# Moving the low-part weight splits and the second norm's low part from the GpSimd engine to the Vector engine for the second half of the block

A Trainium2 kernel in raw Bass, reviewed for correctness before it was run.

## The reference

~~~python
import math
import jax, jax.numpy as jnp
from jax import lax
import numpy as np
D_MODEL = 2048
BATCH = 1
SEQ = 256
DEPTH = 1
N_META = 16
GRID_W = 64
ROW_WIN = 8
COL_WIN = 16
NA_HEAD_DIM = 64
NA_WIDTH = D_MODEL // 2
NA_HEADS = NA_WIDTH // NA_HEAD_DIM
SSM_WIDTH = D_MODEL // 2
SSM_GROUP = 16
SSM_GROUPS = SSM_WIDTH // SSM_GROUP
SSM_STATE = 64
DT_MIN = 1e-3
DT_MAX = 1e-1
D_FF = ((8 * D_MODEL // 3 + 255) // 256) * 256
CONV_W = 3
RMS_EPS = 1e-6
IN_SPLITS = [NA_WIDTH, 2 * NA_WIDTH, 3 * NA_WIDTH, 3 * NA_WIDTH + SSM_WIDTH,
             3 * NA_WIDTH + SSM_WIDTH + D_MODEL]
IN_COLS = 3 * NA_WIDTH + SSM_WIDTH + 2 * D_MODEL
kernel_name = "hybrid_natten_s5_convffn_encoder"
def rms_norm(x, g):
    xf = x.astype(jnp.float32)
    y = xf * lax.rsqrt(jnp.mean(xf * xf, axis=-1, keepdims=True) + RMS_EPS)
    return (y * g.astype(jnp.float32)).astype(x.dtype)
def neighbourhood_attention(q, k, v, rpb):
    b, L, h, dh = q.shape
    rows = (L - N_META) // GRID_W
    kr = min(ROW_WIN, rows)
    scale = dh ** -0.5
    qm, km, vm = q[:, :N_META], k[:, :N_META], v[:, :N_META]
    qg = q[:, N_META:].reshape(b, rows, GRID_W, h, dh)
    kg = k[:, N_META:].reshape(b, rows, GRID_W, h, dh)
    vg = v[:, N_META:].reshape(b, rows, GRID_W, h, dh)
    s_m = jnp.einsum('bqhd,bkhd->bhqk', qm, km).astype(jnp.float32) * scale
    p_m = jax.nn.softmax(s_m, axis=-1).astype(v.dtype)
    o_m = jnp.einsum('bhqk,bkhd->bqhd', p_m, vm)
    r_idx = jnp.arange(rows)
    row_start = jnp.clip(r_idx - kr // 2, 0, rows - kr)
    dr = row_start[:, None] + jnp.arange(kr)[None] - r_idx[:, None] + (ROW_WIN - 1)
    c_idx = jnp.arange(GRID_W)
    col_start = jnp.clip(c_idx - COL_WIN // 2, 0, GRID_W - COL_WIN)
    col_keys = col_start[:, None] + jnp.arange(COL_WIN)[None]
    dc = col_keys - c_idx[:, None] + (COL_WIN - 1)
    def row_block(args):
        q_r, r0, dr_r = args
        k_rows = lax.dynamic_slice_in_dim(kg, r0, kr, axis=1)
        v_rows = lax.dynamic_slice_in_dim(vg, r0, kr, axis=1)
        k_win = k_rows[:, :, col_keys]
        v_win = v_rows[:, :, col_keys]
        bias = rpb[:, dr_r[:, None, None], dc[None]]
        s_loc = (jnp.einsum('bchd,bicjhd->bhcij', q_r, k_win).astype(jnp.float32) * scale
                 + jnp.transpose(bias, (0, 2, 1, 3))[None].astype(jnp.float32))
        s_loc = s_loc.reshape(b, h, GRID_W, kr * COL_WIN)
        s_meta = jnp.einsum('bchd,bmhd->bhcm', q_r, km).astype(jnp.float32) * scale
        p = jax.nn.softmax(jnp.concatenate([s_loc, s_meta], axis=-1), axis=-1).astype(v.dtype)
        p_loc = p[..., :kr * COL_WIN].reshape(b, h, GRID_W, kr, COL_WIN)
        p_meta = p[..., kr * COL_WIN:]
        return (jnp.einsum('bhcij,bicjhd->bchd', p_loc, v_win)
                + jnp.einsum('bhcm,bmhd->bchd', p_meta, vm))
    o_g = lax.map(row_block, (jnp.moveaxis(qg, 1, 0), row_start, dr))
    o_g = jnp.moveaxis(o_g, 0, 1).reshape(b, rows * GRID_W, h, dh)
    return jnp.concatenate([o_m, o_g], axis=1)
def _ssm_combine(left, right):
    a_l, b_l = left
    a_r, b_r = right
    return a_r * a_l, a_r * b_l + b_r
def s5_direction(u, lam_re, lam_im, log_step, b_re, b_im, c_re, c_im, reverse):
    f32 = jnp.float32
    lam = lax.complex(lam_re.astype(f32), lam_im.astype(f32))
    step = jnp.exp(log_step.astype(f32))[:, None]
    lam_bar = jnp.exp(lam * step)
    b_mat = lax.complex(b_re.astype(f32), b_im.astype(f32))
    b_bar = ((lam_bar - 1.0) / lam)[..., None] * b_mat
    bu = jnp.einsum('blgc,gnc->blgn', u.astype(jnp.complex64), b_bar)
    a = jnp.broadcast_to(lam_bar, bu.shape)
    _, states = lax.associative_scan(_ssm_combine, (a, bu), axis=1, reverse=reverse)
    c_mat = lax.complex(c_re.astype(f32), c_im.astype(f32))
    return jnp.real(jnp.einsum('blgn,gcn->blgc', states, c_mat))
def s5_branch(u, lam_re, lam_im, log_step, b_re, b_im, c_re, c_im, d_skip, w_glu):
    b, L, _ = u.shape
    ug = u.astype(jnp.float32).reshape(b, L, SSM_GROUPS, SSM_GROUP)
    y = (s5_direction(ug, lam_re[0], lam_im[0], log_step[0], b_re[0], b_im[0], c_re[0], c_im[0], False)
         + s5_direction(ug, lam_re[1], lam_im[1], log_step[1], b_re[1], b_im[1], c_re[1], c_im[1], True)
         + ug * d_skip.astype(jnp.float32).reshape(SSM_GROUPS, SSM_GROUP))
    y = jax.nn.gelu(y.reshape(b, L, SSM_WIDTH).astype(u.dtype))
    return y * jax.nn.sigmoid(y @ w_glu)
def conv_gated_ffn(h, w_up, conv_w, conv_b, w_down):
    a, g = jnp.split(h @ w_up, 2, axis=-1)
    ap = jnp.pad(a, ((0, 0), (1, 1), (0, 0)))
    a = ap[:, :-2] * conv_w[0] + ap[:, 1:-1] * conv_w[1] + ap[:, 2:] * conv_w[2] + conv_b
    return (jax.nn.gelu(a) * g) @ w_down
def setup_inputs(seed: int = 0) -> dict:
    key = jax.random.key(seed)
    ks = jax.random.split(key, 24)
    f32 = jnp.float32
    G, N, C = SSM_GROUPS, SSM_STATE, SSM_GROUP
    def nrm(k, shape, scale):
        return jax.random.normal(k, shape, f32) * scale
    n_idx = jnp.arange(N, dtype=f32)
    lam_re = -0.5 + 0.01 * jax.random.normal(ks[5], (DEPTH, 2, G, N), f32)
    lam_im = math.pi * n_idx + 0.01 * jax.random.normal(ks[6], (DEPTH, 2, G, N), f32)
    log_step = jax.random.uniform(ks[7], (DEPTH, 2, G), f32, math.log(DT_MIN), math.log(DT_MAX))
    b_scale = (2.0 * C) ** -0.5
    c_scale = (2.0 * N) ** -0.5
    return {
        "x": nrm(ks[0], (BATCH, SEQ, D_MODEL), 1.0),
        "meta_tokens": nrm(ks[1], (N_META, D_MODEL), 1.0),
        "norm1_g": 1.0 + nrm(ks[2], (DEPTH, D_MODEL), 0.02),
        "w_in": nrm(ks[3], (DEPTH, D_MODEL, IN_COLS), D_MODEL ** -0.5),
        "na_rpb": nrm(ks[4], (DEPTH, NA_HEADS, 2 * ROW_WIN - 1, 2 * COL_WIN - 1), 0.02),
        "ssm_lam_re": lam_re,
        "ssm_lam_im": lam_im,
        "ssm_log_step": log_step,
        "ssm_b_re": nrm(ks[8], (DEPTH, 2, G, N, C), b_scale),
        "ssm_b_im": nrm(ks[9], (DEPTH, 2, G, N, C), b_scale),
        "ssm_c_re": nrm(ks[10], (DEPTH, 2, G, C, N), c_scale),
        "ssm_c_im": nrm(ks[11], (DEPTH, 2, G, C, N), c_scale),
        "ssm_d": nrm(ks[12], (DEPTH, SSM_WIDTH), 1.0),
        "w_glu": nrm(ks[13], (DEPTH, SSM_WIDTH, SSM_WIDTH), SSM_WIDTH ** -0.5),
        "w_proj_na": nrm(ks[14], (DEPTH, NA_WIDTH, D_MODEL), NA_WIDTH ** -0.5),
        "w_proj_ssm": nrm(ks[15], (DEPTH, SSM_WIDTH, D_MODEL), SSM_WIDTH ** -0.5),
        "w_out": nrm(ks[16], (DEPTH, D_MODEL, D_MODEL), D_MODEL ** -0.5),
        "norm2_g": 1.0 + nrm(ks[17], (DEPTH, D_MODEL), 0.02),
        "w_up": nrm(ks[18], (DEPTH, D_MODEL, 2 * D_FF), D_MODEL ** -0.5),
        "conv_w": nrm(ks[19], (DEPTH, CONV_W, D_FF), CONV_W ** -0.5),
        "conv_b": nrm(ks[20], (DEPTH, D_FF), 0.01),
        "w_down": nrm(ks[21], (DEPTH, D_FF, D_MODEL), D_FF ** -0.5),
        "final_g": 1.0 + nrm(ks[22], (D_MODEL,), 0.02),
    }
def reference(x, meta_tokens, norm1_g, w_in, na_rpb, ssm_lam_re, ssm_lam_im, ssm_log_step,
              ssm_b_re, ssm_b_im, ssm_c_re, ssm_c_im, ssm_d, w_glu, w_proj_na, w_proj_ssm,
              w_out, norm2_g, w_up, conv_w, conv_b, w_down, final_g):
    b = x.shape[0]
    meta = jnp.broadcast_to(meta_tokens.astype(x.dtype)[None], (b, N_META, D_MODEL))
    h = jnp.concatenate([meta, x], axis=1)
    L = h.shape[1]
    for l in range(DEPTH):
        hn = rms_norm(h, norm1_g[l])
        q, k, v, u, g_na, g_ssm = jnp.split(hn @ w_in[l], IN_SPLITS, axis=-1)
        q = q.reshape(b, L, NA_HEADS, NA_HEAD_DIM)
        k = k.reshape(b, L, NA_HEADS, NA_HEAD_DIM)
        v = v.reshape(b, L, NA_HEADS, NA_HEAD_DIM)
        y_na = neighbourhood_attention(q, k, v, na_rpb[l]).reshape(b, L, NA_WIDTH) @ w_proj_na[l]
        y_ssm = s5_branch(u, ssm_lam_re[l], ssm_lam_im[l], ssm_log_step[l], ssm_b_re[l],
                          ssm_b_im[l], ssm_c_re[l], ssm_c_im[l], ssm_d[l], w_glu[l]) @ w_proj_ssm[l]
        mixed = jax.nn.sigmoid(g_na) * y_na + jax.nn.sigmoid(g_ssm) * y_ssm
        h = h + mixed @ w_out[l]
        h = h + conv_gated_ffn(rms_norm(h, norm2_g[l]), w_up[l], conv_w[l], conv_b[l], w_down[l])
    h = rms_norm(h, final_g)
    return h[:, N_META:]
_drawn_inputs = setup_inputs
def setup_inputs(seed=0):
    import zlib
    import numpy as np
    out = dict(_drawn_inputs(seed))
    spreads = {}
    factors = {'norm1_g': 8.0,
     'na_rpb': 23.808,
     'ssm_lam_re': 64.0,
     'ssm_lam_im': 27.286,
     'ssm_log_step': 25.911,
     'ssm_b_re': 39.76,
     'ssm_b_im': 39.432,
     'ssm_c_re': 39.392,
     'ssm_c_im': 39.568,
     'norm2_g': 3.647,
     'conv_b': 23.946,
     'final_g': 7.971}
    for name, (base, spread) in spreads.items():
        noise = np.random.default_rng([zlib.crc32(name.encode()), seed]).standard_normal(out[name].shape)
        drawn = base * np.exp(spread * noise) if base else spread * noise
        out[name] = __import__('jax').numpy.asarray(drawn.astype(out[name].dtype))
    for name, factor in factors.items():
        out[name] = (out[name] * factor).astype(out[name].dtype)
    return out
~~~

## The kernel before

This version passed the check below.

Parts that the change does not touch are left out, as marked.

~~~python
import math
from contextlib import ExitStack
import numpy as np
import concourse.bass as bass
from concourse import mybir
D_MODEL = 2048
SEQ = 256
N_META = 16
GRID_W = 64
ROW_WIN = 8
COL_WIN = 16
DH = 64
HEADS = (D_MODEL // 2) // DH
HALF = D_MODEL // 2
GROUP = 16
GROUPS = HALF // GROUP
STATE = 64
D_FF = ((8 * D_MODEL // 3 + 255) // 256) * 256
EPS = 1e-6
SEED = 4
DIRS = 2
P = 128
L = N_META + SEQ
LIVE = N_META - 2
NL = L - LIVE
KT = D_MODEL // P
KH = HALF // P
FT = D_FF // P
DEPTH = 4
UNIT = 1024
CB = 256
UKT = UNIT // CB
G_SCAN = 6
G_SSM = 2
G_ATT = 2 * KT // 2 - G_SCAN - G_SSM
CHUNK = 4
NCH = L // CHUNK
PAIRS = GROUPS // 2
SCAN_STEPS = 6
WSLOTS = 4
GSLOTS = 4
PB = P // (2 * GROUP)
PPU = PAIRS // (4 * G_SSM)
GRID_ROWS = SEQ // GRID_W
SCALE = DH ** -0.5
MASKED = -1e30
PADW = 2 * GRID_W - 1
RPB_COLS = 2 * COL_WIN - 1
QROWS = P // GRID_W
DROWS = 2 * GRID_ROWS - 1
EWIN = GRID_ROWS + QROWS * (SEQ // P - 1)
TWO_PI_HI = 6.28125
TWO_PI_MID = 0.0019350051879882812
TWO_PI_LO = 2 * math.pi - TWO_PI_HI - TWO_PI_MID
ROUND = 1.5 * 2 ** 23
PI_BELOW = 3.1415925
def encoder_block(nc, x, meta, norm1_g, w_in, rpb, lam_re, lam_im, log_step, b_re, b_im, c_re, c_im,
                  ssm_d, w_glu, w_proj_na, w_proj_ssm, w_out, norm2_g, w_up, conv_w, conv_b, w_down,
                  final_g, out):
    F = mybir.dt.float32
    R = mybir.dt.float32r
    ACT = mybir.ActivationFunctionType
    ALU = mybir.AluOpType
    AX = mybir.AxisListType
    ds = bass.ds
    q_d = nc.dram_tensor("q_scratch", [KH, P, NL], F, kind="Internal").ap()
    k_d = nc.dram_tensor("k_scratch", [KH, P, L], F, kind="Internal").ap()
    v_d = nc.dram_tensor("v_scratch", [L, HALF], F, kind="Internal").ap()
    xT_d = nc.dram_tensor("xT_scratch", [P, KT * L], F, kind="Internal").ap()
    pad_d = nc.dram_tensor("rpb_scratch", [HEADS * DROWS, PADW], F, kind="Internal").ap()
    skew_d = nc.dram_tensor("skew_scratch", [GRID_W, HEADS * DROWS, GRID_W], F, kind="Internal").ap()
    ctx = ExitStack()
    with ctx:
        def sem(name):
            return ctx.enter_context(nc.semaphore(name))
# ... lines 76 to 103 left out
        X = at("scan_states", 0, [P, NCH + 1, 2 * DIRS, PAIRS])
# ... lines 105 to 112 left out
        U = at("u_chunks", o_u, [P, PAIRS, NCH])
# ... lines 114 to 119 left out
        BB = at("b_bar", o_p, [P, DIRS * PAIRS, 3, GROUP])
        CC = at("c_slots", o_p + 12288, [P, DIRS * PAIRS, 3, GROUP])
# ... lines 122 to 144 left out
        WT = at("w_tr", o_g + 8192, [P, 2, 2 * DIRS, P])
# ... lines 146 to 156 left out
        S = at("scores", o_a + 13472, [P, 2, 2, L])
        PT = at("probs_t", o_a + 17824, [P, 2, 2 * SEQ])
# ... lines 159 to 176 left out
        ps = ctx.enter_context(nc.psum_tensor("ps", [P, 8, 512], F))
# ... lines 178 to 280 left out
        U_U, U_V, U_K, U_Q, U_G = 0, 16, 32, 48, 64
        U_GLU = U_G + 64
        U_PROJ = U_GLU + 8
        U_OUT = U_PROJ + 32
        U_UP = U_OUT + 32
        U_DOWN = U_UP + 4 * FT
        U_END = U_DOWN + 2 * FT
        ITERS_IN = 2
# ... lines 289 to 293 left out
        def _(sp):
            for h in range(2):
# ... lines 296 to 299 left out
                sp.dma_start(xtok[0:N_META, 2, cs], x[0, 2 * P - N_META:SEQ, cs]).then_inc(s_x[h], 16)
            def load(base_u, k, src):
                if isinstance(base_u, int) and base_u + k < DEPTH:
                    pass
# ... lines 304 to 306 left out
                if len(src.shape) == 3:
                    dst = dst.rearrange("p (t c) -> p t c", t=src.shape[1])
                sp.dma_start(dst, src).then_inc(s_raw[k % DEPTH], 16)
            def load_in(first, col0, i, units=range(8)):
                for k in units:
                    load(first + 8 * i, k, kblock(w_in[0], i * (2 * CB) + (col0 + (k // 4) * CB), k % 4))
            load_in(U_U, 3 * HALF, 0, range(DEPTH))
            sp.wait_ge(s_xt, KT)
            sp.dma_start(xT_d, x0T[:, :, :].rearrange("p k t -> p (k t)")).then_inc(s_spill, 16)
            load_in(U_U, 3 * HALF, 0, range(DEPTH, 8))
            with sp.Fori(1, ITERS_IN) as i:
# ... lines 318 to 353 left out
        def hi_unit(act, base_u, k):
# ... lines 355 to 357 left out
            act.activation(slot(whi, k), slot(raw, k), ACT.Copy).then_inc(s_hi, 1)
        def lo_unit(pool, base_u, k):
            pool.wait_ge(s_hi, base_u + (k + 1))
            pool.tensor_tensor(slot(wlo, k), slot(raw, k), slot(whi, k).bitcast(F), ALU.subtract).then_inc(s_lo, 1)
        def split_loop(eng, unit, first, iters, per):
            with eng.Fori(0, iters) as i:
                for k in range(per):
                    unit(eng, (first + DEPTH) + per * i, k)
        def norm_lo(pool, which, n):
            with pool.Fori(0, KT // DEPTH) as i:
                for k in range(DEPTH):
                    pool.wait_ge(s_nh, DEPTH * i + (KT * which + k + 1))
                    pool.tensor_tensor(hnl[:, ds(DEPTH * i + k, 1), 0:n].rearrange("p k n -> p (k n)"), tr[:, k, 0:n],
                                       hnh[:, ds(DEPTH * i + k, 1), 0:n].rearrange("p k n -> p (k n)").bitcast(F),
                                       ALU.subtract).then_inc(s_nl, 1)
        def matrices(eng, dst, powers, tab, first, second, pair, sl, d, t1, t2):
            n = powers.shape[3]
# ... lines 375 to 400 left out
        def _(pool):
# ... lines 402 to 423 left out
            for k in range(DEPTH - 1):
                lo_unit(pool, 0, k)
            norm_lo(pool, 0, L)
            lo_unit(pool, 0, DEPTH - 1)
            pool.dma_start(pad_d, padt[:, 0:PADW]).then_inc(s_pad1, 16)
            pool.wait_ge(s_pad1, 16)
            pool.dma_start(pad_d[:, GRID_W - COL_WIN:GRID_W - COL_WIN + RPB_COLS].rearrange("(h d) c -> h d c", h=HEADS),
                           rpb[0, :, ROW_WIN - GRID_ROWS:ROW_WIN - GRID_ROWS + DROWS, :]).then_inc(s_pad2, 16)
            split_loop(pool, lo_unit, U_U, ITERS_IN, 8)
            split_loop(pool, lo_unit, U_V, ITERS_IN - 1, 8)
            def w_bwd(p, k):
                pool.wait_ge(s_wtp, p + (k - WSLOTS + 2 + SEED))
# ... lines 436 to 442 left out
            for k in range(8):
                if k in (3, 5):
                    w_bwd(0, k - 3)
                lo_unit(pool, U_K - 8 + DEPTH, k)
            with pool.Fori(0, ITERS_IN - 1) as i:
                for k in range(8):
# ... lines 449 to 451 left out
            pool.wait_ge(s_lo, U_Q + DEPTH)
            split_loop(pool, lo_unit, U_Q, ITERS_IN, 8)
            split_loop(pool, lo_unit, U_G, G_SCAN // 2 - 1, 8)
            def g_bwd(p, k):
                pool.wait_ge(s_yps, p + (k - GSLOTS + 2 + SEED))
                g_make(pool, p + k, k % GSLOTS, 1, t1p, t2p).then_inc(s_gp, 2)
                pool.drain()
            pool.wait_ge(s_kst, 16 * 16)
            pool.wait_ge(s_vst, 16 * 8)
            pool.memset(Gn[:, :, :, :, :], 0.0).then_inc(s_bz, 1)
            pool.drain()
            for k in range(0, GSLOTS, 2):
                g_bwd(0, k)
                for n in range(4):
                    lo_unit(pool, U_G + 4 * G_SCAN - 8 + DEPTH, 2 * k + n)
            with pool.Fori(0, G_SSM - 1) as i:
                for k in range(4):
                    for n in range(0, PPU, 2):
                        g_bwd(4 * PPU * i, PPU * k + n + GSLOTS)
            for k in range(3):
                for n in range(0, PPU, 2):
                    g_bwd(PAIRS - 4 * PPU, PPU * k + n + GSLOTS)
            pool.wait_ge(s_lo, U_G + 4 * (G_SCAN + G_SSM) + DEPTH)
            with pool.Fori(0, HEADS // 4) as i:
                for k in range(4):
                    if k % 2 == 0:
                        for hh in range(2):
                            pool.wait_ge(s_bl[k + hh], 32 * i + 32)
                            pool.tensor_tensor(bi[:, k + hh, :, :], bi[:, k + hh, :, :],
                                               mask[:, :].unsqueeze(1).to_broadcast([P, EWIN, GRID_W]), ALU.add)\
                                .then_inc(s_bm, 1)
                    lo_unit(pool, (U_G + DEPTH + 4 * (G_SCAN + G_SSM)) + 8 * i, 2 * k)
                    lo_unit(pool, (U_G + DEPTH + 4 * (G_SCAN + G_SSM)) + 8 * i, 2 * k + 1)
            for k in range(8):
                lo_unit(pool, U_GLU + DEPTH, k)
            split_loop(pool, lo_unit, U_PROJ, 4, 8)
            split_loop(pool, lo_unit, U_OUT, 4, 8)
            norm_lo(pool, 1, NL)
            split_loop(pool, lo_unit, U_UP, FT // 4, 16)
            split_loop(pool, lo_unit, U_DOWN, FT // 2 - 1, 4)
        @block.scalar
        def _(act):
            for seeded in (s_ptsb, s_g, s_ge, s_u, s_kev, s_vtd, s_vcp, s_wts, s_tm, s_ysa):
                act.sem_inc(seeded, SEED)
            for n, g in enumerate((norm1_g[0], norm2_g[0])):
                act.dma_start(grow[n * KT:(n + 1) * KT, :], g.rearrange("(k p) -> k p", p=P)).then_inc(s_gain, 16)
            def squares(src, tile, t, ring, k, lo, n):
                act.wait_ge(s_sq_used, t + (SEED - ring.shape[1]))
                act.activation(ring[:, k, 0:n], src[:, ds(tile, 1), lo:lo + n].rearrange("p k n -> p (k n)"),
                               ACT.Square).then_inc(s_sq, 1)
            def norm_root(which, n):
                act.wait_ge(s_var, which + 1)
                act.activation(rstd[:, 0:n], rstd[:, 0:n], ACT.Sqrt).then_inc(s_sd, 1)
            def norm_hi(which, n):
                with act.Fori(0, KT // DEPTH) as i:
                    for k in range(DEPTH):
                        act.wait_ge(s_nt, DEPTH * i + (KT * which + k + 1))
                        act.activation(hnh[:, ds(DEPTH * i + k, 1), 0:n].rearrange("p k n -> p (k n)"),
                                       tr[:, k, 0:n], ACT.Copy).then_inc(s_nh, 1)
            def root_table():
                act.drain()
                act.activation(stat[:, 0, 0, 0:1], ones[:, 0:1], ACT.Sqrt)
            act.wait_ge(s_const, 1)
            root_table()
            with act.Fori(0, KT // DEPTH) as i:
                for k in range(DEPTH):
                    act.wait_ge(s_xt, DEPTH * i + (k + 1))
                    squares(x0T, DEPTH * i + k, DEPTH * i + (k + 1), tr, k, 0, L)
            for k in range(DEPTH - 1):
                hi_unit(act, 0, k)
# ... lines 522 to 528 left out
            for n in range(3):
                act.dma_start(crow[n % 2 * FT:(n % 2 + 1) * FT, n // 2, :],
                              conv_w[0, n].rearrange("(k p) -> k p", p=P)).then_inc(s_par, 16)
            act.dma_start(crow[FT:2 * FT, 1, :], conv_b[0].rearrange("(k p) -> k p", p=P)).then_inc(s_par, 16)
            for r, b in enumerate((b_re, b_im)):
                for d in range(DIRS):
# ... lines 535 to 541 left out
            with act.Fori(0, ITERS_IN) as i:
                for k in range(2):
# ... lines 544 to 546 left out
                    for m in range(2):
                        for b in range(PB):
                            for j in range(CHUNK):
                                src = ps[32 * b:32 * b + 32, 2 * k + m, 0:L].rearrange("p (c j) -> p j c", j=CHUNK)
                                pair = i * (4 * PB) + ((2 * k + m) * PB + b)
                                last = act.activation(U[32 * j:32 * j + 32, ds(pair, 1), :].rearrange("p a c -> p (a c)"),
                                                      src[:, j, :], ACT.Copy)
                    last.then_inc(s_u, 1)
            v = lambda n: prm[:, n, :]
# ... lines 556 to 655 left out
            def tm_copy(p, k):
# ... lines 657 to 661 left out
                last.then_inc(s_tm, 1)
            def act_copy(dst, src):
                return act.activation(dst, src, ACT.Copy)
            def tm_block(i, last):
# ... lines 666 to 727 left out
            act.drain()
            act.activation(ygh[:, :, :], yT[:, :, LIVE:L], ACT.Copy).then_inc(s_ygh, 1)
            att_iteration(0, True, False)
            with act.Fori(1, HEADS // 4 - 1) as i:
# ... lines 732 to 736 left out
            for q in range(2):
                for n in range(4):
# ... lines 739 to 743 left out
                    if q:
                        gate = (gate_na, gate_ssm)[n % 2][:, KT // 2 * (n // 2):KT // 2 * (n // 2 + 1), :]
                        act.activation(gate, gate, ACT.Sigmoid).then_inc(s_gs, 1)
                act.wait_ge(s_used, U_GLU + 4 * (q + 1))
                if q:
                    act.wait_ge(s_z, 4)
# ... lines 750 to 756 left out
            with act.Fori(0, 4) as i:
                for k in range(2):
                    for n in range(4):
                        hi_unit(act, (U_PROJ + DEPTH) + 8 * i, 4 * k + n)
                    for m in range(2):
                        act.wait_ge(s_mx, 4 * i + (2 * k + m + 1) + SEED)
                        act.activation(hnh[:, ds(4 * i + (2 * k + m), 1), 0:NL].rearrange("p k n -> p (k n)"),
                                       mt[:, 2 * k + m, :], ACT.Copy).then_inc(s_mh, 1)
            act.wait_ge(s_mx, KT + SEED)
            act.dma_start(xT[:, :, :].rearrange("p k t -> p (k t)"), xT_d).then_inc(s_xre, 16)
            with act.Fori(0, 4) as i:
                for k in range(2):
                    for n in range(4):
                        hi_unit(act, (U_OUT + DEPTH) + 8 * i, 4 * k + n)
                    act.wait_ge(s_h1, 2 * i + (k + 1 + SEED))
                    for m in range(2):
                        tile = 4 * i + (2 * k + m)
                        squares(xT, tile, tile + (KT + 1), sq, m, LIVE, NL)
            root_table()
            norm_root(1, NL)
            norm_hi(1, NL)
            with act.Fori(0, FT // 4) as i:
                for k in range(2):
                    for n in range(4):
                        hi_unit(act, (U_UP + DEPTH) + 16 * i, 8 * k + n)
                    act.wait_ge(s_used, 16 * i + (U_UP + 8 * k + 4))
                    if k == 0:
                        act.wait_ge(s_ge, 4 * i + SEED)
                    for m in range(2):
                        f = 4 * i + (2 * k + m)
                        act.activation(cv[:, k, m, :], ps[:, 4 * k + m, 2:NL], ACT.Identity,
                                       scale=cvw[:, ds(f + FT, 1)], bias=cvw[:, ds(f + 3 * FT, 1)]).then_inc(s_c, 1)
                    for n in range(4, 8):
                        hi_unit(act, (U_UP + DEPTH) + 16 * i, 8 * k + n)
                    if k == 0:
                        act.wait_ge(s_fl, 4 * i + SEED)
# ... lines 793 to 795 left out
                    for m in range(2):
                        act.wait_ge(s_fm, 4 * i + (2 * k + m + 1) + SEED)
                        act.activation(ah[:, ds(4 * i + (2 * k + m), 1), :].rearrange("p k n -> p (k n)"),
                                       ge[:, k, m, :], ACT.Copy).then_inc(s_fh, 1)
            act.wait_ge(s_fl, FT + SEED)
            act.dma_start(grep[:, :], final_g.rearrange("(a n) -> a n", a=1).to_broadcast([P, D_MODEL])).then_inc(s_fg, 16)
            split_loop(act, hi_unit, U_DOWN, FT // 2 - 1, 4)
            root_table()
            for n in range(KT // 2):
                act.wait_ge(s_ot, n + 1)
                act.activation(sqt[:, n % 2, :], ps[:, n, :], ACT.Square, accum_out=fin[:, 0, n:n + 1]).then_inc(s_sum, 1)
                act.drain()
            act.wait_ge(s_var, 3)
            act.activation(fin[:, 1, 4:6], fin[:, 1, 2:4], ACT.Sqrt).then_inc(s_sd, 1)
            act.wait_ge(s_rs, 1)
            act.activation(otok[:, 1, :], otok[:, 1, :], ACT.Copy, scale=fin[:, 1, 7:8]).then_inc(s_oc1, 1)
        @block.vector
        def _(dve):
            for seeded in (s_nm, s_al, s_mx, s_h1, s_fm, s_fl, s_ssb, s_ysb):
                dve.sem_inc(seeded, SEED)
            for k in range(KT):
                dve.wait_ge(s_xtp, k + 1)
                dve.tensor_copy(x0T[:, k, :], ps[:, k % 4, 0:L]).then_inc(s_xt, 1)
            def norm(which, lo, n):
                dve.wait_ge(s_ss, which + 1)
                dve.tensor_scalar(rstd[:, 0:n], ps[:, 6, 0:n], 1.0 / D_MODEL, EPS, ALU.mult, ALU.add).then_inc(s_var, 1)
                if which == 0:
                    dve.wait_ge(s_gtp, 1)
                    dve.tensor_copy(gains[:, :], ps[:, 7, 0:2 * KT]).then_inc(s_gcp, 1)
                dve.wait_ge(s_sd, which + 1)
                dve.reciprocal(rstd[:, 0:n], rstd[:, 0:n])
                dve.drain()
                src = xT if which else x0T
                if which < 2:
                    with dve.Fori(0, KT // DEPTH) as i:
                        for k in range(DEPTH):
                            dve.wait_ge(s_nl, DEPTH * i + (KT * which + SEED))
                            dve.scalar_tensor_tensor(
                                out=tr[:, k, 0:n], in0=src[:, ds(DEPTH * i + k, 1), lo:lo + n].rearrange("p k n -> p (k n)"),
                                scalar=gains[:, ds(DEPTH * i + (KT * which + k), 1)], in1=rstd[:, 0:n],
                                op0=ALU.mult, op1=ALU.mult).then_inc(s_nt, 1)
            norm(0, 0, L)
            dve.wait_ge(s_par, 16 * 16)
            dve.tensor_copy(rows[:, 2, :].rearrange("p (g n) -> p g n", g=2),
                            lst[:, 0:2].unsqueeze(2).to_broadcast([DIRS * PAIRS, 2, STATE])).then_inc(s_rows, 1)
            dve.wait_ge(s_ptp, 1)
            dve.tensor_copy(cvw[:, :], ps[:, 7, 48:48 + 4 * FT])
            full = [2 * GROUP, PAIRS, 2 * GROUP]
            dve.memset(dD[:, :, :], 0.0)
            dve.drain()
            dve.tensor_tensor(dD[0:2 * GROUP, :, :], ident[0:2 * GROUP, 0:2 * GROUP].unsqueeze(1).to_broadcast(full),
                              ps[0:2 * GROUP, 7, 416:448].unsqueeze(2).to_broadcast(full), ALU.mult)
            dve.tensor_copy(prm[:, 0:3, :], ps[:, 7, 224:416].rearrange("p (a b) -> p a b", a=3)).then_inc(s_pcp, 1)
            dve.drain()
            v = lambda n: prm[:, n, :]
            def mul(o, a, b):
                dve.tensor_tensor(o, a, b, ALU.mult)
            def cmul(o, a, b, t):
                mul(t[0], a[0], b[0])
                mul(t[1], a[1], b[1])
                mul(t[2], a[0], b[1])
                mul(t[3], a[1], b[0])
                dve.drain()
                dve.tensor_tensor(o[0], t[0], t[1], ALU.subtract)
                dve.tensor_tensor(o[1], t[2], t[3], ALU.add)
                dve.drain()
            dve.wait_ge(s_pa, 1)
            mul(v(4), v(0), v(3))
            mul(v(5), v(1), v(3))
            dve.drain()
            dve.tensor_scalar(v(10), v(5), 1.0 / (2 * math.pi), ROUND, ALU.mult, ALU.add).then_inc(s_pcp, 1)
            dve.drain()
            dve.tensor_scalar(v(10), v(10), ROUND, None, ALU.subtract)
            for c in (TWO_PI_HI, TWO_PI_MID, TWO_PI_LO):
                dve.drain()
                dve.scalar_tensor_tensor(out=v(5), in0=v(10), scalar=-c, in1=v(5), op0=ALU.mult, op1=ALU.add)
            dve.drain()
            dve.tensor_scalar(v(7), v(5), PI_BELOW, -PI_BELOW, ALU.min, ALU.max).then_inc(s_pcp, 1)
            dve.wait_ge(s_pa, 3)
            mul(v(10), v(9), v(9))
            dve.drain()
            dve.tensor_scalar(v(10), v(10), -2.0, 1.0, ALU.mult, ALU.add)
            dve.memset(pw[:, 0, 0, :], 1.0)
            dve.memset(pw[:, 0, 1, :], 0.0)
# ... lines 880 to 888 left out
            cmul((pw[:, 4, 0, :], pw[:, 4, 1, :]), a2, a2, tmp)
            dve.tensor_scalar(v(15), a1[0], 1.0, None, ALU.subtract)
            mul(v(16), v(0), v(0))
            mul(v(17), v(1), v(1))
# ... lines 893 to 900 left out
            dve.tensor_tensor(v(18), v(18), v(19), ALU.add)
            dve.tensor_tensor(v(20), v(20), v(21), ALU.subtract)
            dve.drain()
            mul(v(18), v(18), v(16))
# ... lines 905 to 942 left out
            def s_copy(p, k):
# ... lines 944 to 946 left out
                dve.tensor_copy(dst[:, 0:2, :], src[:, 0:2, :])
                dve.tensor_copy(dst[:, 2:4, :], src[:, 2:4, ::-1]).then_inc(s_ssb, 1)
            dve.wait_ge(s_bz, 1)
            w_fwd(0, 0)
# ... lines 951 to 992 left out
            sm3 = sm[:, :, :, :].rearrange("p a b c -> p (a b) c")
            dve.tensor_scalar(smf, ps[0:2, 2:4, 0:P], SCALE, None, ALU.mult)
            dve.drain()
            dve.reduce_max(smx[:, 0, :], sm3, AX.X)
            dve.drain()
            dve.tensor_tensor(sm3, sm3, smx[:, 0, :].unsqueeze(2).to_broadcast([2, HEADS, N_META]), ALU.subtract)\
               .then_inc(s_m2, 1)
            dve.wait_ge(s_m3, 1)
# ... lines 1001 to 1003 left out
            dve.drain()
            dve.tensor_tensor(sm3, sm3, smx[:, 1, :].unsqueeze(2).to_broadcast([2, HEADS, N_META]), ALU.mult)\
               .then_inc(s_m4, 1)
            def out_block(i, last):
                for k in range(0, 4 * PPU, 2):
# ... lines 1009 to 1012 left out
                    if k % PPU == PPU - 2:
                        lo_unit(dve, (U_G + DEPTH + 4 * G_SCAN) + 4 * i, k // PPU)
            dve.wait_ge(s_lo, U_G + DEPTH + 4 * G_SCAN)
            with dve.Fori(0, G_SSM - 1) as i:
                out_block(i, False)
            out_block(G_SSM - 1, True)
            def att_scores(i, k):
# ... lines 1020 to 1023 left out
                for t in range(2):
                    e0 = QROWS * (1 - t)
                    dve.scalar_tensor_tensor(
                        out=S[:, k % 2, t, N_META:L], in0=ps[:, bank + t, N_META:L], scalar=SCALE,
                        in1=bi[:, k, e0:e0 + GRID_ROWS, :].rearrange("p a b -> p (a b)"), op0=ALU.mult, op1=ALU.add)
                dve.tensor_scalar(S[:, k % 2, :, 0:N_META], ps[:, bank:bank + 2, 0:N_META], SCALE, None, ALU.mult)
                dve.drain()
                dve.reduce_max(stat[:, k, 0, :], S[:, k % 2, :, :], AX.X)
                dve.drain()
                dve.tensor_scalar(stat[:, k, 0, :], stat[:, k, 0, :], -1.0, None, ALU.mult).then_inc(s_nm, 1)
            def att_norm(i, k):
                dve.wait_ge(s_e, 4 * i + (k + 1))
                dve.reciprocal(stat[:, k, 1, :], stat[:, k, 1, :])
                dve.drain()
                for t in range(2):
                    last = dve.tensor_scalar(S[:, k % 2, t, :], S[:, k % 2, t, :], stat[:, k, 1, t:t + 1], None, ALU.mult)
                last.then_inc(s_p, 1)
            def att_lo(i, j):
                dve.wait_ge(s_ah, 2 * i + (j + 1))
                dve.tensor_tensor(anl[:, ds(2 * i + j, 1), 2:NL].rearrange("p k n -> p (k n)"),
                                  ps[:, 5, 0:SEQ],
                                  anh[:, ds(2 * i + j, 1), 2:NL].rearrange("p k n -> p (k n)").bitcast(F),
                                  ALU.subtract).then_inc(s_al, 1)
            def att_iteration(i, start):
                for k in range(4):
                    att_scores(i, k)
                    if start and k == 0:
                        dve.wait_ge(s_ysa, PAIRS + SEED)
                        dve.wait_ge(s_ygh, 1)
                        dve.tensor_tensor(ygl[:, :, :], yT[:, :, LIVE:L], ygh[:, :, :].bitcast(F), ALU.subtract).then_inc(s_ygl, 1)
                    att_norm(i, k)
                    if k % 2 == 0 and (k or not start):
                        att_lo(i, k // 2 - 1)
            att_iteration(0, True)
            with dve.Fori(1, G_ATT // 2) as i:
                att_iteration(i, False)
            att_lo(HEADS // 4 - 1, 1)
            dve.wait_ge(s_m8, 1)
            dve.tensor_tensor(anl[:, :, 0:2], ps[:, 3, 0:2 * KH].rearrange("p (b t) -> p b t", t=2),
                              anh[:, :, 0:2].bitcast(F), ALU.subtract).then_inc(s_mal, 1)
            for n in range(KH):
                dve.wait_ge(s_sg, n + 1)
                if n >= 4:
                    dve.wait_ge(s_zl, n - 3)
                dve.tensor_tensor(mt[:, n % 4, :], yT[:, n, LIVE:L], gt[:, n % 4, :], ALU.mult).then_inc(s_z, 1)
                if n % 4 == 3:
                    for m in range(n - 3, n + 1):
                        dve.wait_ge(s_zh, m + 1)
                        dve.tensor_tensor(zl[:, m, :], mt[:, m % 4, :], zh[:, m, :].bitcast(F), ALU.subtract).then_inc(s_zl, 1)
            dve.wait_ge(s_gs, 4)
            dve.wait_ge(s_zl, KH)
            with dve.Fori(0, 4) as i:
                for k in range(2):
                    dve.wait_ge(s_used, 8 * i + (U_PROJ + 4 * (k + 1)))
                    for m in range(2):
                        f = 4 * i + (2 * k + m)
                        dve.tensor_tensor(mt[:, 2 * k + m, :], ps[:, 4 * k + m, 0:NL],
                                          gate_na[:, ds(f, 1), :].rearrange("p k n -> p (k n)"), ALU.mult)
                        dve.tensor_tensor(gt[:, 2 * k + m, :], ps[:, 4 * k + 2 + m, 0:NL],
                                          gate_ssm[:, ds(f, 1), :].rearrange("p k n -> p (k n)"), ALU.mult)
                    dve.drain()
                    for m in range(2):
                        dve.tensor_tensor(mt[:, 2 * k + m, :], mt[:, 2 * k + m, :], gt[:, 2 * k + m, :], ALU.add).then_inc(s_mx, 1)
                    for m in range(2):
                        f = 4 * i + (2 * k + m)
                        dve.wait_ge(s_mh, f + 1)
                        dve.tensor_tensor(hnl[:, ds(f, 1), 0:NL].rearrange("p k n -> p (k n)"), mt[:, 2 * k + m, :],
                                          hnh[:, ds(f, 1), 0:NL].rearrange("p k n -> p (k n)").bitcast(F),
                                          ALU.subtract).then_inc(s_ml, 1)
            dve.wait_ge(s_xre, 16)
            with dve.Fori(0, 4) as i:
                for k in range(2):
                    dve.wait_ge(s_used, 8 * i + (U_OUT + 4 * (k + 1)))
                    for m in range(2):
                        h = xT[:, ds(4 * i + (2 * k + m), 1), LIVE:L].rearrange("p k n -> p (k n)")
                        last = dve.tensor_tensor(h, h, ps[:, 2 * k + m, 0:NL], ALU.add)
                    last.then_inc(s_h1, 1)
            norm(1, LIVE, NL)
            with dve.Fori(0, FT // 4) as i:
                for k in range(2):
                    for m in range(2):
                        f = 4 * i + (2 * k + m)
                        dve.wait_ge(s_c, f + 1)
                        c = cv[:, k, m, :]
                        dve.scalar_tensor_tensor(out=c, in0=ps[:, 4 * k + m, 1:NL - 1], scalar=cvw[:, ds(f, 1)], in1=c,
                                                 op0=ALU.mult, op1=ALU.add)
                        dve.drain()
                        dve.scalar_tensor_tensor(out=cv[:, k, m, 0:SEQ - 1], in0=ps[:, 4 * k + m, 3:NL],
                                                 scalar=cvw[:, ds(f + 2 * FT, 1)], in1=cv[:, k, m, 0:SEQ - 1],
                                                 op0=ALU.mult, op1=ALU.add).then_inc(s_cd, 1)
                    dve.wait_ge(s_used, 16 * i + (U_UP + 8 * (k + 1)))
                    for m in range(2):
                        dve.wait_ge(s_ge, 4 * i + (2 * k + m + 1) + SEED)
                        dve.tensor_tensor(ge[:, k, m, :], ge[:, k, m, :], ps[:, 4 * k + 2 + m, 0:SEQ], ALU.mult)\
                           .then_inc(s_fm, 1)
                    for m in range(2):
                        f = 4 * i + (2 * k + m)
                        dve.wait_ge(s_fh, f + 1)
                        dve.tensor_tensor(al[:, ds(f, 1), :].rearrange("p k n -> p (k n)"), ge[:, k, m, :],
                                          ah[:, ds(f, 1), :].rearrange("p k n -> p (k n)").bitcast(F),
                                          ALU.subtract).then_inc(s_fl, 1)
            for m in range(0, KT, 2):
                dve.wait_ge(s_used, U_END - 1 if m < KH else U_END)
                h = xT[:, m:m + 2, N_META:L]
                dve.tensor_tensor(h, h, ps[:, m // 2, :].rearrange("p (a b) -> p a b", a=2), ALU.add).then_inc(s_h2, 1)
            dve.wait_ge(s_fg, 16)
            for n in range(KT // 2):
                dve.wait_ge(s_ot, n + 1)
                dve.wait_ge(s_sum, n + 1)
                g, t = n // 2, n % 2
                dve.tensor_tensor(otok[:, t, 512 * g:512 * (g + 1)], ps[:, n, :], grep[:, 512 * g:512 * (g + 1)],
                                  ALU.mult)
            dve.drain()
            dve.reduce_sum(fin[:, 1, 0:2], fin[:, 0, :].rearrange("p (g t) -> p t g", t=2), AX.X)
            dve.drain()
            dve.tensor_scalar(fin[:, 1, 2:4], fin[:, 1, 0:2], 1.0 / D_MODEL, EPS, ALU.mult, ALU.add).then_inc(s_var, 1)
            dve.wait_ge(s_sd, 3)
            dve.reciprocal(fin[:, 1, 6:8], fin[:, 1, 4:6]).then_inc(s_rs, 1)
            dve.drain()
            dve.tensor_scalar(otok[:, 0, :], otok[:, 0, :], fin[:, 1, 6:7], None, ALU.mult).then_inc(s_oc, 1)
        @block.tensor
        def _(pe):
            for seeded in (s_pv, s_sq_used, s_vtp, s_ptps, s_wtp, s_sps, s_yps):
                pe.sem_inc(seeded, SEED)
            mm = nc.tensor.matmul
            def half_unit(base_u, k, q, units, m, xh, xl, lo, n, bank):
                if m == 0:
                    pe.wait_ge(s_lo, base_u + (k + 1))
                for t in range(UKT):
                    kt = q * UKT + t
                    cols = slice(t * CB + m * P, t * CB + (m + 1) * P)
                    o = ps[:, bank, 0:n]
                    mm(o, slot(whi, k)[:, cols], xh[:, kt, lo:lo + n], start=kt == 0, stop=False)
                    mm(o, slot(whi, k)[:, cols], xl[:, kt, lo:lo + n], start=False, stop=False)
                    ins = mm(o, slot(wlo, k)[:, cols], xh[:, kt, lo:lo + n], start=False, stop=kt == units * UKT - 1)
                if m == 1:
                    ins.then_inc(s_used, 1)
            def product(base_u, k0, units, xh, xl, lo, n, banks, split_before=None, split=s_nl):
                for q in range(units):
                    if split_before is not None:
                        pe.wait_ge(split, split_before + UKT * (q + 1))
                    for m in range(2):
                        half_unit(base_u, k0 + q, q, units, m, xh, xl, lo, n, banks[m])
            pe.wait_ge(s_const, 2)
            for k in range(KT):
# ... lines 1169 to 1176 left out
            def norm_sum(t, first, last, ring, k, n):
                pe.wait_ge(s_sq, t)
                mm(ps[:, 6, 0:n], ones[:, :], ring[:, k, 0:n], start=first, stop=last).then_inc(s_sq_used, 1)
            def norm_summed(which):
                pe.wait_ge(s_sq_used, KT * (which + 1) + SEED)
                pe.nop().then_inc(s_ss, 1)
            for k in range(KT):
                norm_sum(k + 1, k == 0, k == KT - 1, tr, k % DEPTH, L)
            norm_summed(0)
            pe.wait_ge(s_gain, 32)
            nc.tensor.transpose(ps[:, 7, 0:2 * KT], grow[:, :], ident[0:2 * KT, 0:2 * KT]).then_inc(s_gtp, 1)
            with pe.Fori(0, ITERS_IN) as i:
                for k in range(2):
                    pe.wait_ge(s_u, 2 * i + (k - 1 + SEED))
                    product(U_U + 8 * i, 4 * k, 4, hnh, hnl, 0, L, (2 * k, 2 * k + 1), SEED)
            pe.wait_ge(s_par, 16 * 16)
            pe.wait_ge(s_rows, 1)
# ... lines 1194 to 1241 left out
            def chunk_in(p, k):
# ... lines 1243 to 1247 left out
                ins.then_inc(s_sps, 1)
            def beside(base_u, k, n, lo, first, second, p, bank):
                for m, step in ((0, first), (1, second)):
                    half_unit(base_u, k, k % 4, 4, m, hnh, hnl, lo, n, bank + m)
# ... lines 1252 to 1412 left out
            def down(base_u, kt, k, first, final):
# ... lines 1414 to 1424 left out
                ins.then_inc(s_used, 1)
            pe.wait_ge(s_fm, FT + SEED)
            for k in range(4):
                down(U_DOWN, k // 2, k, k < 2, False)
# ... lines 1429 to 1440 left out
_INS = ["x", "meta_tokens", "norm1_g", "w_in", "na_rpb", "ssm_lam_re", "ssm_lam_im", "ssm_log_step", "ssm_b_re",
        "ssm_b_im", "ssm_c_re", "ssm_c_im", "ssm_d", "w_glu", "w_proj_na", "w_proj_ssm", "w_out", "norm2_g",
        "w_up", "conv_w", "conv_b", "w_down", "final_g"]
def kernel(**inputs):
# ... lines 1445 to 1450 left out
    for name in _INS:
        a = _np.ascontiguousarray(inputs[name])
        arrays[f"in_{name}"] = a
        args.append(nc.dram_tensor(f"in_{name}", a.shape, _mybir.dt.from_np(a.dtype), kind="ExternalInput").ap())
    args.append(nc.dram_tensor("out_h", (1, SEQ, D_MODEL), _mybir.dt.float32, kind="ExternalOutput").ap())
# ... lines 1456 to 1459 left out
~~~

## The change

The change takes the `lo_unit` subtractions of the GLU, projection, output, up and down weights off GpSimd, where two-input elementwise work is slow, and puts them on the Vector engine. Except for the down weights, which get a loop of their own, they are interleaved with the Vector work that consumes each product. The second RMS norm is unrolled into `norm_tiles`, so that the Vector engine writes each normalised tile and then forms the previous tile's low part itself. GpSimd finishes after the attention phase.

~~~diff
--- before.py
+++ after.py
@@ -481,15 +481,8 @@
                                                mask[:, :].unsqueeze(1).to_broadcast([P, EWIN, GRID_W]), ALU.add)\
                                 .then_inc(s_bm, 1)
                     lo_unit(pool, (U_G + DEPTH + 4 * (G_SCAN + G_SSM)) + 8 * i, 2 * k)
                     lo_unit(pool, (U_G + DEPTH + 4 * (G_SCAN + G_SSM)) + 8 * i, 2 * k + 1)
-            for k in range(8):
-                lo_unit(pool, U_GLU + DEPTH, k)
-            split_loop(pool, lo_unit, U_PROJ, 4, 8)
-            split_loop(pool, lo_unit, U_OUT, 4, 8)
-            norm_lo(pool, 1, NL)
-            split_loop(pool, lo_unit, U_UP, FT // 4, 16)
-            split_loop(pool, lo_unit, U_DOWN, FT // 2 - 1, 4)
         @block.scalar
         def _(act):
             for seeded in (s_ptsb, s_g, s_ge, s_u, s_kev, s_vtd, s_vcp, s_wts, s_tm, s_ysa):
                 act.sem_inc(seeded, SEED)
@@ -824,17 +817,30 @@
                     dve.tensor_copy(gains[:, :], ps[:, 7, 0:2 * KT]).then_inc(s_gcp, 1)
                 dve.wait_ge(s_sd, which + 1)
                 dve.reciprocal(rstd[:, 0:n], rstd[:, 0:n])
                 dve.drain()
-                src = xT if which else x0T
-                if which < 2:
+                if which == 0:
                     with dve.Fori(0, KT // DEPTH) as i:
                         for k in range(DEPTH):
-                            dve.wait_ge(s_nl, DEPTH * i + (KT * which + SEED))
+                            dve.wait_ge(s_nl, DEPTH * i + SEED)
                             dve.scalar_tensor_tensor(
-                                out=tr[:, k, 0:n], in0=src[:, ds(DEPTH * i + k, 1), lo:lo + n].rearrange("p k n -> p (k n)"),
-                                scalar=gains[:, ds(DEPTH * i + (KT * which + k), 1)], in1=rstd[:, 0:n],
+                                out=tr[:, k, 0:n], in0=x0T[:, ds(DEPTH * i + k, 1), lo:lo + n].rearrange("p k n -> p (k n)"),
+                                scalar=gains[:, ds(DEPTH * i + k, 1)], in1=rstd[:, 0:n],
                                 op0=ALU.mult, op1=ALU.mult).then_inc(s_nt, 1)
+            def norm_lo_tile(k, n):
+                dve.wait_ge(s_nh, KT + k + 1)
+                dve.tensor_tensor(hnl[:, k, 0:n], tr[:, k % DEPTH, 0:n], hnh[:, k, 0:n].bitcast(F), ALU.subtract)\
+                   .then_inc(s_nl, 1)
+            def norm_tiles(lo, n):
+                for k in range(KT):
+                    if k >= DEPTH:
+                        dve.wait_ge(s_nl, KT + k - DEPTH + 1 + SEED)
+                    dve.scalar_tensor_tensor(out=tr[:, k % DEPTH, 0:n], in0=xT[:, k, lo:lo + n],
+                                             scalar=gains[:, KT + k:KT + k + 1], in1=rstd[:, 0:n],
+                                             op0=ALU.mult, op1=ALU.mult).then_inc(s_nt, 1)
+                    if k:
+                        norm_lo_tile(k - 1, n)
+                norm_lo_tile(KT - 1, n)
             norm(0, 0, L)
             dve.wait_ge(s_par, 16 * 16)
             dve.tensor_copy(rows[:, 2, :].rearrange("p (g n) -> p g n", g=2),
                             lst[:, 0:2].unsqueeze(2).to_broadcast([DIRS * PAIRS, 2, STATE])).then_inc(s_rows, 1)
@@ -1061,8 +1067,11 @@
             dve.wait_ge(s_m8, 1)
             dve.tensor_tensor(anl[:, :, 0:2], ps[:, 3, 0:2 * KH].rearrange("p (b t) -> p b t", t=2),
                               anh[:, :, 0:2].bitcast(F), ALU.subtract).then_inc(s_mal, 1)
             for n in range(KH):
+                if n % 4 == 0:
+                    for k in range(n, n + 4):
+                        lo_unit(dve, U_GLU + DEPTH, k)
                 dve.wait_ge(s_sg, n + 1)
                 if n >= 4:
                     dve.wait_ge(s_zl, n - 3)
                 dve.tensor_tensor(mt[:, n % 4, :], yT[:, n, LIVE:L], gt[:, n % 4, :], ALU.mult).then_inc(s_z, 1)
@@ -1073,8 +1082,10 @@
             dve.wait_ge(s_gs, 4)
             dve.wait_ge(s_zl, KH)
             with dve.Fori(0, 4) as i:
                 for k in range(2):
+                    for n in range(4):
+                        lo_unit(dve, (U_PROJ + DEPTH) + 8 * i, 4 * k + n)
                     dve.wait_ge(s_used, 8 * i + (U_PROJ + 4 * (k + 1)))
                     for m in range(2):
                         f = 4 * i + (2 * k + m)
                         dve.tensor_tensor(mt[:, 2 * k + m, :], ps[:, 4 * k + m, 0:NL],
@@ -1092,16 +1103,21 @@
                                           ALU.subtract).then_inc(s_ml, 1)
             dve.wait_ge(s_xre, 16)
             with dve.Fori(0, 4) as i:
                 for k in range(2):
+                    for n in range(4):
+                        lo_unit(dve, (U_OUT + DEPTH) + 8 * i, 4 * k + n)
                     dve.wait_ge(s_used, 8 * i + (U_OUT + 4 * (k + 1)))
                     for m in range(2):
                         h = xT[:, ds(4 * i + (2 * k + m), 1), LIVE:L].rearrange("p k n -> p (k n)")
                         last = dve.tensor_tensor(h, h, ps[:, 2 * k + m, 0:NL], ALU.add)
                     last.then_inc(s_h1, 1)
             norm(1, LIVE, NL)
+            norm_tiles(LIVE, NL)
             with dve.Fori(0, FT // 4) as i:
                 for k in range(2):
+                    for n in range(4):
+                        lo_unit(dve, (U_UP + DEPTH) + 16 * i, 8 * k + n)
                     for m in range(2):
                         f = 4 * i + (2 * k + m)
                         dve.wait_ge(s_c, f + 1)
                         c = cv[:, k, m, :]
@@ -1110,8 +1126,10 @@
                         dve.drain()
                         dve.scalar_tensor_tensor(out=cv[:, k, m, 0:SEQ - 1], in0=ps[:, 4 * k + m, 3:NL],
                                                  scalar=cvw[:, ds(f + 2 * FT, 1)], in1=cv[:, k, m, 0:SEQ - 1],
                                                  op0=ALU.mult, op1=ALU.add).then_inc(s_cd, 1)
+                    for n in range(4, 8):
+                        lo_unit(dve, (U_UP + DEPTH) + 16 * i, 8 * k + n)
                     dve.wait_ge(s_used, 16 * i + (U_UP + 8 * (k + 1)))
                     for m in range(2):
                         dve.wait_ge(s_ge, 4 * i + (2 * k + m + 1) + SEED)
                         dve.tensor_tensor(ge[:, k, m, :], ge[:, k, m, :], ps[:, 4 * k + 2 + m, 0:SEQ], ALU.mult)\
@@ -1121,8 +1139,9 @@
                         dve.wait_ge(s_fh, f + 1)
                         dve.tensor_tensor(al[:, ds(f, 1), :].rearrange("p k n -> p (k n)"), ge[:, k, m, :],
                                           ah[:, ds(f, 1), :].rearrange("p k n -> p (k n)").bitcast(F),
                                           ALU.subtract).then_inc(s_fl, 1)
+            split_loop(dve, lo_unit, U_DOWN, FT // 2 - 1, 4)
             for m in range(0, KT, 2):
                 dve.wait_ge(s_used, U_END - 1 if m < KH else U_END)
                 h = xT[:, m:m + 2, N_META:L]
                 dve.tensor_tensor(h, h, ps[:, m // 2, :].rearrange("p (a b) -> p a b", a=2), ALU.add).then_inc(s_h2, 1)
~~~

## The check

The check is the build for the chip, then a run in the instruction-level simulator with its race detector on. The run must end, and the outputs must be finite and agree with the reference within bounds. The ways it can end:

A. it passes
B. a data race: two accesses to the same memory (SBUF, PSUM or DRAM) that nothing orders, a PSUM bank conflict among them
C. a semaphore race: a wait that different increments can meet, or an increment or clear that is not ordered with a wait and can change what the wait sees
D. deadlock or hang: instructions wait on each other for ever, whether the build finds the cycle, the simulator stops, or the run times out
E. NaN or inf turns up in an output or on the way
F. wrong values: finite, but they differ from the reference by more than the check allows
G. a read of memory that was never written or still holds another tile's data, or an access out of bounds
H. the build refuses the kernel: no space, an operand or instruction that the hardware rules do not allow, or a check of the builder such as low-precision accumulation
I. the chip stops the program with an error

## The review, before the run

**Unit coverage.** With `U_GLU = 128`, GpSimd's attention loop covers units 100 to 131. The Vector engine then covers:
- GLU loop: 132–139
- PROJ: 140–171
- OUT: 172–203
- UP, 11 trips of 16: 204–379
- DOWN, 21 trips of 4, ending at `U_END - 1`

No unit is missed or repeated, so the totals on `s_lo` are right.

**Deadlock, GLU.** Units 132–135 are split before `z` 0–3. Their high parts need `s_used` 129–132, which rests on GpSimd's units. Units 136–139 need PE on 132–135, already split. The visible order closes. The one new dependency is that `lo(132)` now follows `dve.wait_ge(s_m8, 1)`. The producer of `s_m8` is not shown, and if it sat behind unit 132 the engines would lock.

**Deadlock, PROJ, OUT, UP, DOWN.** Each step splits the next group before it waits on `s_used` for the current one. In UP the first batch feeds the second half of the same step, and the second batch feeds the next step. ACT issues the high parts in the same order relative to `s_c`, `s_fm` and `s_fl`. Safe.

**Second norm.**
- A `tr` slot is rewritten at tile `k >= 4` after `s_nl >= KT + k - DEPTH + 1 + SEED`, which is exactly the low part of tile `k - 4`.
- That low part waited on `s_nh >= KT + k + 1`, so ACT's read of the slot is covered too.
- `hnl` is free because OUT's last `s_used` wait is already past.
- GpSimd's 16 increments of `s_nl` are long ordered through PE. Safe.

**Slots and operands.** `wlo`, `whi` and `raw` reuse still goes through `s_lo`, `s_hi` and `s_used`. The Vector engine already ran the same `lo_unit` in `out_block`, so dtype and build rules are proven. The arithmetic is unchanged.

**Least trusted: the handover of `s_lo` from GpSimd to the Vector engine at unit 132.** `s_lo` is one counter, and each wait assumes that increments arrive in unit order. The existing code guards its visible handovers, among them:
- `dve.wait_ge(s_lo, U_G + DEPTH + 4 * G_SCAN)`, value 92, before the Vector engine starts unit 92
- `pool.wait_ge(s_lo, U_G + 4 * (G_SCAN + G_SSM) + DEPTH)`, value 100, before GpSimd starts unit 100

The new GLU code has no `dve.wait_ge(s_lo, U_GLU + DEPTH)`. The Vector engine's `lo(132)` waits only for `s_hi >= 133`. The four-slot ring makes that high part depend on unit 128 being used by PE, which gives `s_lo >= 129`. Nothing there covers GpSimd's `lo(129)`, `lo(130)` and `lo(131)`.

The last `s_bm` increments do not help either. GpSimd issues them at `k == 2` of its last trip, before units 128–131.

So, as far as the printed waits go, with `s_lo` at 129 the next increment may be GpSimd's 129 or the Vector engine's 132. As far as the printed waits go, PE's wait for 130, `pe.wait_ge(s_lo, base_u + (k + 1))`, can be met by either. By the same printed waits, PE could then read `wlo` slot 1 before it is written. The SP loads' slot-reuse wait appears to sit on the same counter and, by the same printed waits, could overwrite `raw` slot 1 early.

In practice GpSimd probably finishes first, so values may be right, but a detector that works from ordering should report the counter.

**What could rescue it.** If the unseen ACT code raises `s_m8` only after `hi(135)`, then `s_used >= 132` implies `s_lo >= 132`, and the handover is ordered by accident. No visible line shows that.

Chances: A 0.24, B 0.06, C 0.59, D 0.07, E 0.01, F 0.01, G 0.01, H 0.01, I 0.00.

Forecast: C

## The result

The version failed with a semaphore race.

~~~text
SemaphoreRace: DVE (I-5647) increments semaphore 112:unit_split from 132 to 133 and is not ordered after SP (I-907)'s wait for it >= 131, which can be met by Pool (I-1862) (incremented it to 131) and also by this update: on hardware the wait may pass after either.
~~~

## The repair

A later version passed the same check. Against the failing version:

~~~diff
--- before.py
+++ after.py
@@ -1061,18 +1061,19 @@
                     if k % 2 == 0 and (k or not start):
                         att_lo(i, k // 2 - 1)
             att_iteration(0, True)
             with dve.Fori(1, G_ATT // 2) as i:
                 att_iteration(i, False)
             att_lo(HEADS // 4 - 1, 1)
             dve.wait_ge(s_m8, 1)
             dve.tensor_tensor(anl[:, :, 0:2], ps[:, 3, 0:2 * KH].rearrange("p (b t) -> p b t", t=2),
                               anh[:, :, 0:2].bitcast(F), ALU.subtract).then_inc(s_mal, 1)
+            dve.wait_ge(s_lo, U_GLU + DEPTH)
             for n in range(KH):
                 if n % 4 == 0:
                     for k in range(n, n + 4):
                         lo_unit(dve, U_GLU + DEPTH, k)
                 dve.wait_ge(s_sg, n + 1)
                 if n >= 4:
                     dve.wait_ge(s_zl, n - 3)
                 dve.tensor_tensor(mt[:, n % 4, :], yT[:, n, LIVE:L], gt[:, n % 4, :], ALU.mult).then_inc(s_z, 1)
                 if n % 4 == 3:
~~~

## Why

**The numbers.** `U_GLU` is 128, so `lo_unit(dve, U_GLU + DEPTH, k)` starts at unit 132. `lo_unit` waits for `s_hi` at `base_u + (k + 1)`, which is 133 for `k = 0`, then adds one to `s_lo`. GpSimd's last loop runs `HEADS // 4` = 4 trips of 8 units from `U_G + DEPTH + 4 * (G_SCAN + G_SSM)` = 100. It therefore owns units 100 to 131 and brings `s_lo` up to 132.

In the message, `unit_split` fits `s_lo`. Pool's increment to 131 is the low part of unit 130, and the Vector engine's increment from 132 to 133 is the low part of unit 132. SP's wait for 131 stands in lines left out. By the count it fits the load of unit 134, which takes the same four-slot ring place (slot 2) as unit 130.

**The fault.** Before the change, GpSimd ran the GLU units right after its attention loop, so program order kept the increments in unit order. The change deletes that loop from GpSimd and adds this to the Vector engine:

`for k in range(n, n + 4):`
`lo_unit(dve, U_GLU + DEPTH, k)`

Nothing makes the Vector engine wait for GpSimd's last units first. Its `s_hi` wait concerns ScalarE's high part of unit 132. Its earlier `dve.wait_ge(s_m8, 1)` did not supply the order either, or the detector would have had no complaint.

A bad order that the printed waits leave open would run as follows:
- `s_lo` stands at 129.
- Pool adds unit 129, and the Vector engine adds unit 132, making 131.
- SP's wait passes while Pool has not split unit 130.
- SP may then load new data over the `raw` slot that Pool still has to read.

PE's waits for 131 and 132 use the same counter, so PE could likewise read a `wlo` slot too early.

In the run, that order did not occur. The Vector engine's increment went from 132 to 133, so all of Pool's had arrived. The detector objects because no wait enforces it.

**The repair.** It adds one line before the GLU loop: `dve.wait_ge(s_lo, U_GLU + DEPTH)`, a wait for 132. Only GpSimd's increments can bring the count from 100, where its last stretch of units begins, to 132. When the Vector engine adds unit 132, every wait for 132 or less can already be met by the increments of units 0 to 131 alone.

This cures the fault, because the ambiguous order becomes impossible. It is the same kind of guard the kernel already had at other handovers of this counter, among them `dve.wait_ge(s_lo, U_G + DEPTH + 4 * G_SCAN)` at 92 and `pool.wait_ge(s_lo, U_G + 4 * (G_SCAN + G_SSM) + DEPTH)` at 100.

**What has nothing to do with it.** The repaired version leaves `norm_tiles`, `norm_lo_tile` and the splits in the PROJ, OUT, UP and DOWN loops as they were, and it passed. The Vector engine owns all units from 132 on, so no later handover of `s_lo` exists.

**Not settled.** The waits inside `hi_unit` and `load` are left out, so it is not visible how far ahead of GpSimd the Vector engine could really get. Why the report names 131 rather than 130 is also not shown.

## On a chip

It could do harm: the Trainium skill's "Trainium Architecture — The Big Picture" says that engines run independently and synchronise only through semaphores, and the tool says that on hardware the wait may pass after either increment. If the Vector engine overtook GpSimd, SP could overwrite a `raw` slot still to be read. In the simulated run GpSimd had finished first, so the damage itself is not run.

## The review in hindsight

The review was right. The deciding step was to compare the new handover at unit 132 with the guarded ones at 92 and 100 and to note that "The new GLU code has no `dve.wait_ge(s_lo, U_GLU + DEPTH)`". That is exactly the line the repair adds. It also foresaw that GpSimd would probably finish first and that an ordering detector would still report the counter.

One detail differs. The review put PE's wait for 130 and slot 1 in front, and named SP's slot-reuse wait second. The tool reported SP's wait for 131, which by the count belongs to slot 2. Its statement that only `s_lo >= 129` was assured rested on waits inside `hi_unit` that are not printed, and the run does not confirm that exact bound.

## What to carry to other kernels

When work that increments a shared counting semaphore moves from one engine to another, find each unit number at which the incrementing engine changes. At each one check that the new engine's first increment there is ordered after the old engine's last, for instance by a wait for the old engine's full count, because program order on the old engine no longer supplies that order. A wait on another semaphore, such as the one for the operand being ready, does not replace it unless it provably follows the old engine's last increment. Existing guards at earlier handovers are a hint that a new one may be due.
